# Second tile's SSD projections, running sums and decay work rescheduled among the first PEER unit's jobs, with the PSUM bank plan reordered to match

A Trainium2 kernel in raw Bass, reviewed for correctness before it was run.

## The reference

~~~python
import math
import jax
import jax.numpy as jnp
from jax import lax
import numpy as np
D_MODEL = 1024
BATCH = 1
SEQ = 256
DEPTH = 1
ATTN_HEADS = 8
HEAD_DIM = 64
ATTN_WIDTH = ATTN_HEADS * HEAD_DIM
IDX_HEADS = 8
IDX_DIM = 32
MAX_TOPK_KEYS = 256
Q_BLOCK = 64
SSD_HEADS = 8
SSD_HEAD_DIM = 64
SSD_WIDTH = SSD_HEADS * SSD_HEAD_DIM
SSD_GROUPS = 2
D_STATE = 128
CONV_WIDTH = 4
CHUNK = 128
MIX_WIDTH = ATTN_WIDTH + SSD_WIDTH
PEER_HEADS = 8
N_KEYS = 128
N_EXPERTS = N_KEYS * N_KEYS
PEER_QUERY_DIM = 256
PEER_HALF = PEER_QUERY_DIM // 2
PEER_SUB_TOPK = 16
PEER_TOPK = 16
TOK_BLOCK = 128
ROPE_THETA = 10000.0
LN_EPS = 1e-5
DEEPNORM_ALPHA = (2 * DEPTH) ** 0.25
DEEPNORM_BETA = (8 * DEPTH) ** -0.25
IN_SIZES = (ATTN_WIDTH, ATTN_WIDTH, ATTN_WIDTH, IDX_HEADS * IDX_DIM, IDX_DIM, IDX_HEADS,
            SSD_WIDTH, SSD_WIDTH + 2 * SSD_GROUPS * D_STATE, SSD_HEADS)
IN_WIDTH = sum(IN_SIZES)
SPLIT_POINTS = tuple(sum(IN_SIZES[:i + 1]) for i in range(len(IN_SIZES) - 1))
XBC_WIDTH = SSD_WIDTH + 2 * SSD_GROUPS * D_STATE
kernel_name = "hymba_dsa_ssd_peer_deepnorm"
def layer_norm(x, g, b):
    xf = x.astype(jnp.float32)
    mu = jnp.mean(xf, -1, keepdims=True)
    var = jnp.mean(jnp.square(xf - mu), -1, keepdims=True)
    y = (xf - mu) * lax.rsqrt(var + LN_EPS)
    return (y * g.astype(jnp.float32) + b.astype(jnp.float32)).astype(x.dtype)
def rope(x, positions):
    d = x.shape[-1]
    inv = ROPE_THETA ** (-jnp.arange(0, d, 2, dtype=jnp.float32) / d)
    ang = positions.astype(jnp.float32)[..., None] * inv
    ang = ang.reshape(ang.shape[:2] + (1,) * (x.ndim - 3) + ang.shape[-1:])
    cos = jnp.cos(ang).astype(x.dtype)
    sin = jnp.sin(ang).astype(x.dtype)
    x1, x2 = x[..., : d // 2], x[..., d // 2:]
    return jnp.concatenate([x1 * cos - x2 * sin, x2 * cos + x1 * sin], axis=-1)
def dsa_attention(q, k, v, iq, ik, iw, positions):
    bsz, seq, _ = q.shape
    q = rope(q.reshape(bsz, seq, ATTN_HEADS, HEAD_DIM), positions)
    k = rope(k.reshape(bsz, seq, ATTN_HEADS, HEAD_DIM), positions)
    v = v.reshape(bsz, seq, ATTN_HEADS, HEAD_DIM)
    iq = rope(iq.reshape(bsz, seq, IDX_HEADS, IDX_DIM), positions)
    ik = rope(ik, positions)
    iw = iw * (IDX_HEADS ** -0.5)
    topk = min(MAX_TOPK_KEYS, seq // 4)
    nb = seq // Q_BLOCK
    key_pos = jnp.arange(seq)
    def blockify(a):
        return a.reshape((bsz, nb, Q_BLOCK) + a.shape[2:]).swapaxes(0, 1)
    def one_block(args):
        qb, iqb, iwb, start = args
        t = start + jnp.arange(Q_BLOCK)
        rel = jax.nn.relu(jnp.einsum('bqhd,bsd->bqhs', iqb, ik) * (IDX_DIM ** -0.5))
        score = jnp.einsum('bqh,bqhs->bqs', iwb, rel).astype(jnp.float32)
        causal = key_pos[None, :] <= t[:, None]
        score = jnp.where(causal[None], score, -jnp.inf)
        _, idx = lax.top_k(score, topk)
        kg = jax.vmap(lambda kb, ib: kb[ib])(k, idx)
        vg = jax.vmap(lambda vb, ib: vb[ib])(v, idx)
        logits = jnp.einsum('bqhd,bqkhd->bqhk', qb, kg).astype(jnp.float32) * (HEAD_DIM ** -0.5)
        valid = idx <= t[None, :, None]
        logits = jnp.where(valid[:, :, None, :], logits, -jnp.inf)
        p = jax.nn.softmax(logits, axis=-1).astype(vg.dtype)
        return jnp.einsum('bqhk,bqkhd->bqhd', p, vg)
    starts = jnp.arange(nb, dtype=jnp.int32) * Q_BLOCK
    out = lax.map(one_block, (blockify(q), blockify(iq), blockify(iw), starts))
    return out.swapaxes(0, 1).reshape(bsz, seq, ATTN_WIDTH)
def segsum(a):
    t = a.shape[-1]
    ac = jnp.cumsum(a, axis=-1)
    seg = ac[..., :, None] - ac[..., None, :]
    mask = jnp.tril(jnp.ones((t, t), dtype=bool))
    return jnp.where(mask, seg, -jnp.inf)
def ssd_scan(xs, dt, a, bm, cm):
    bsz, seq, nh, hp = xs.shape
    nc = seq // CHUNK
    rep = nh // bm.shape[2]
    bm = jnp.repeat(bm, rep, axis=2)
    cm = jnp.repeat(cm, rep, axis=2)
    n = bm.shape[-1]
    xc = (xs * dt[..., None]).reshape(bsz, nc, CHUNK, nh, hp)
    bc = bm.reshape(bsz, nc, CHUNK, nh, n)
    cc = cm.reshape(bsz, nc, CHUNK, nh, n)
    ac = (dt * a).reshape(bsz, nc, CHUNK, nh).transpose(0, 3, 1, 2)
    a_cum = jnp.cumsum(ac, axis=-1)
    decay_in = jnp.exp(segsum(ac))
    cb = jnp.einsum('bclhn,bcshn->bhcls', cc, bc)
    y_diag = jnp.einsum('bhcls,bcshp->bclhp', cb * decay_in, xc)
    decay_to_end = jnp.exp(a_cum[..., -1:] - a_cum).transpose(0, 2, 3, 1)
    states = jnp.einsum('bclhn,bclhp->bchpn', bc, xc * decay_to_end[..., None])
    states = jnp.concatenate([jnp.zeros_like(states[:, :1]), states], axis=1)
    chunk_decay = jnp.exp(segsum(jnp.pad(a_cum[..., -1], ((0, 0), (0, 0), (1, 0)))))
    carried = jnp.einsum('bhzc,bchpn->bzhpn', chunk_decay, states)[:, :-1]
    y_off = jnp.einsum('bclhn,bchpn->bclhp', cc, carried) * jnp.exp(a_cum).transpose(0, 2, 3, 1)[..., None]
    return (y_diag + y_off).reshape(bsz, seq, nh, hp)
def ssd_mixer(z, xbc, dt, conv_w, conv_b, dt_bias, a_log, d_skip, norm_w):
    bsz, seq, _ = z.shape
    xbc = lax.conv_general_dilated(
        xbc, conv_w[:, None, :].astype(xbc.dtype), window_strides=(1,),
        padding=[(CONV_WIDTH - 1, 0)], dimension_numbers=('NWC', 'WIO', 'NWC'),
        feature_group_count=XBC_WIDTH) + conv_b.astype(xbc.dtype)
    xbc = jax.nn.silu(xbc).astype(jnp.float32)
    xs = xbc[..., :SSD_WIDTH].reshape(bsz, seq, SSD_HEADS, SSD_HEAD_DIM)
    bm = xbc[..., SSD_WIDTH:SSD_WIDTH + SSD_GROUPS * D_STATE].reshape(bsz, seq, SSD_GROUPS, D_STATE)
    cm = xbc[..., SSD_WIDTH + SSD_GROUPS * D_STATE:].reshape(bsz, seq, SSD_GROUPS, D_STATE)
    dt = jax.nn.softplus(dt.astype(jnp.float32) + dt_bias.astype(jnp.float32))
    a = -jnp.exp(a_log.astype(jnp.float32))
    y = ssd_scan(xs, dt, a, bm, cm) + xs * d_skip.astype(jnp.float32)[:, None]
    y = y.reshape(bsz, seq, SSD_WIDTH) * jax.nn.silu(z.astype(jnp.float32))
    yg = y.reshape(bsz, seq, SSD_GROUPS, SSD_WIDTH // SSD_GROUPS)
    yg = yg * lax.rsqrt(jnp.mean(jnp.square(yg), -1, keepdims=True) + LN_EPS)
    y = yg.reshape(bsz, seq, SSD_WIDTH) * norm_w.astype(jnp.float32)
    return y.astype(z.dtype)
def token_mix(x, positions, w_in, conv_w, conv_b, dt_bias, a_log, d_skip, norm_w, w_out):
    proj = x @ w_in
    q, k, v, iq, ik, iw, z, xbc, dt = jnp.split(proj, SPLIT_POINTS, axis=-1)
    attn = dsa_attention(q, k, v, iq, ik, iw, positions)
    ssd = ssd_mixer(z, xbc, dt, conv_w, conv_b, dt_bias, a_log, d_skip, norm_w)
    return jnp.concatenate([attn, ssd], axis=-1) @ w_out
def peer(h, wq, k1, k2, u, v):
    bsz, seq, dm = h.shape
    xt = h.reshape(-1, dm)
    ntok = xt.shape[0]
    q = (xt @ wq).reshape(ntok, PEER_HEADS, 2, PEER_HALF)
    s1 = jnp.einsum('nhd,kd->nhk', q[:, :, 0], k1).astype(jnp.float32)
    s2 = jnp.einsum('nhd,kd->nhk', q[:, :, 1], k2).astype(jnp.float32)
    v1, i1 = lax.top_k(s1, PEER_SUB_TOPK)
    v2, i2 = lax.top_k(s2, PEER_SUB_TOPK)
    cand = (v1[..., :, None] + v2[..., None, :]).reshape(ntok, PEER_HEADS, -1)
    cidx = (i1[..., :, None] * N_KEYS + i2[..., None, :]).reshape(ntok, PEER_HEADS, -1)
    best, pos = lax.top_k(cand, PEER_TOPK)
    eidx = jnp.take_along_axis(cidx, pos, axis=-1).reshape(ntok, PEER_HEADS * PEER_TOPK)
    gate = jax.nn.softmax(best, axis=-1).reshape(ntok, PEER_HEADS * PEER_TOPK).astype(h.dtype)
    nb = ntok // TOK_BLOCK
    def one_block(args):
        xb, ib, gb = args
        act = jax.nn.gelu(jnp.einsum('td,tkd->tk', xb, u[ib]), approximate=False) * gb
        return jnp.einsum('tk,tkd->td', act, v[ib])
    out = lax.map(one_block, (xt.reshape(nb, TOK_BLOCK, dm),
                              eidx.reshape(nb, TOK_BLOCK, -1),
                              gate.reshape(nb, TOK_BLOCK, -1)))
    return out.reshape(bsz, seq, dm)
def setup_inputs(seed: int = 0) -> dict:
    key = jax.random.key(seed)
    ks = jax.random.split(key, 20)
    f32 = jnp.float32
    x = jax.random.normal(ks[0], (BATCH, SEQ, D_MODEL), f32)
    positions = jnp.broadcast_to(jnp.arange(SEQ, dtype=jnp.int32), (BATCH, SEQ))
    col_scale = jnp.ones((IN_WIDTH,), f32).at[2 * ATTN_WIDTH:3 * ATTN_WIDTH].set(DEEPNORM_BETA)
    w_in = jax.random.normal(ks[1], (DEPTH, D_MODEL, IN_WIDTH), f32) * (D_MODEL ** -0.5) * col_scale
    conv_w = jax.random.normal(ks[2], (DEPTH, CONV_WIDTH, XBC_WIDTH), f32) * (CONV_WIDTH ** -0.5)
    conv_b = 0.02 * jax.random.normal(ks[3], (DEPTH, XBC_WIDTH), f32)
    dt0 = jnp.exp(jax.random.uniform(ks[4], (DEPTH, SSD_HEADS), f32, math.log(1e-3), math.log(1e-1)))
    dt_bias = dt0 + jnp.log(-jnp.expm1(-dt0))
    a_log = jnp.log(jax.random.uniform(ks[5], (DEPTH, SSD_HEADS), f32, 1.0, 16.0))
    d_skip = 1.0 + 0.1 * jax.random.normal(ks[6], (DEPTH, SSD_HEADS), f32)
    ssm_norm_w = 1.0 + 0.02 * jax.random.normal(ks[7], (DEPTH, SSD_WIDTH), f32)
    w_out = jax.random.normal(ks[8], (DEPTH, MIX_WIDTH, D_MODEL), f32) * (MIX_WIDTH ** -0.5) * DEEPNORM_BETA
    ln1_g = 1.0 + 0.02 * jax.random.normal(ks[9], (DEPTH, D_MODEL), f32)
    ln1_b = 0.02 * jax.random.normal(ks[10], (DEPTH, D_MODEL), f32)
    peer_wq = jax.random.normal(ks[11], (DEPTH, D_MODEL, PEER_HEADS * PEER_QUERY_DIM), f32) * (D_MODEL ** -0.5)
    peer_k1 = jax.random.normal(ks[12], (DEPTH, N_KEYS, PEER_HALF), f32) * (PEER_HALF ** -0.5)
    peer_k2 = jax.random.normal(ks[13], (DEPTH, N_KEYS, PEER_HALF), f32) * (PEER_HALF ** -0.5)
    peer_u = jax.random.normal(ks[14], (DEPTH, N_EXPERTS, D_MODEL), f32) * (D_MODEL ** -0.5)
    peer_v = jax.random.normal(ks[15], (DEPTH, N_EXPERTS, D_MODEL), f32) * DEEPNORM_BETA
    ln2_g = 1.0 + 0.02 * jax.random.normal(ks[16], (DEPTH, D_MODEL), f32)
    ln2_b = 0.02 * jax.random.normal(ks[17], (DEPTH, D_MODEL), f32)
    return {"x": x, "positions": positions, "w_in": w_in, "conv_w": conv_w, "conv_b": conv_b,
            "dt_bias": dt_bias, "a_log": a_log, "d_skip": d_skip, "ssm_norm_w": ssm_norm_w,
            "w_out": w_out, "ln1_g": ln1_g, "ln1_b": ln1_b, "peer_wq": peer_wq,
            "peer_k1": peer_k1, "peer_k2": peer_k2, "peer_u": peer_u, "peer_v": peer_v,
            "ln2_g": ln2_g, "ln2_b": ln2_b}
def reference(x, positions, w_in, conv_w, conv_b, dt_bias, a_log, d_skip, ssm_norm_w,
              w_out, ln1_g, ln1_b, peer_wq, peer_k1, peer_k2, peer_u, peer_v, ln2_g, ln2_b):
    for i in range(DEPTH):
        mix = token_mix(x, positions, w_in[i], conv_w[i], conv_b[i], dt_bias[i], a_log[i],
                        d_skip[i], ssm_norm_w[i], w_out[i])
        x = layer_norm(DEEPNORM_ALPHA * x + mix, ln1_g[i], ln1_b[i])
        ffn = peer(x, peer_wq[i], peer_k1[i], peer_k2[i], peer_u[i], peer_v[i])
        x = layer_norm(DEEPNORM_ALPHA * x + ffn, ln2_g[i], ln2_b[i])
    return x
_drawn_inputs = setup_inputs
def setup_inputs(seed=0):
    import zlib
    import numpy as np
    out = dict(_drawn_inputs(seed))
    spreads = {}
    factors = {}
    for name, (base, spread) in spreads.items():
        noise = np.random.default_rng([zlib.crc32(name.encode()), seed]).standard_normal(out[name].shape)
        drawn = base * np.exp(spread * noise) if base else spread * noise
        out[name] = jnp.asarray(drawn.astype(out[name].dtype))
    for name, factor in factors.items():
        out[name] = (out[name] * factor).astype(out[name].dtype)
    return out
~~~

## The kernel before

This version passed the check below.

Parts that the change does not touch are left out, as marked.

~~~python
from contextlib import ExitStack
import concourse.bass as bass
import numpy as np
from concourse import mybir
P = 128
D_MODEL, SEQ = 1024, 256
TILES = SEQ // P
KT = D_MODEL // P
HEADS, HEAD_DIM = 8, 64
ATTN_WIDTH = HEADS * HEAD_DIM
IDX_HEADS, IDX_DIM = 8, 32
TOPK_KEYS = min(256, SEQ // 4)
SSD_HEADS, SSD_WIDTH, GROUPS, CONV_WIDTH = 8, 512, 2, 4
GROUP_HEADS = SSD_HEADS // GROUPS
IDX_COLS = IDX_HEADS * IDX_DIM + IDX_DIM + IDX_HEADS
XBC_WIDTH = SSD_WIDTH + 2 * GROUPS * P
CT = XBC_WIDTH // P
Q0, K0, V0, I0 = 0, ATTN_WIDTH, 2 * ATTN_WIDTH, 3 * ATTN_WIDTH
Z0 = I0 + IDX_COLS
X0 = Z0 + SSD_WIDTH
DT0 = X0 + XBC_WIDTH
PEER_HEADS, N_KEYS, PEER_TOPK = 8, 128, 16
SIDES = 2 * PEER_HEADS
UNITS = TILES * PEER_HEADS
SLOTS = PEER_TOPK
ROPE_THETA, LN_EPS = 10000.0, 1e-5
ALPHA = 2.0 ** 0.25
TWO_PI = 2.0 * np.pi
TWO_PI_HI = 6.28125
TWO_PI_MID = float(np.float32(np.round((TWO_PI - TWO_PI_HI) * 2.0 ** 20) / 2.0 ** 20))
TWO_PI_LO = float(np.float32(TWO_PI - TWO_PI_HI - TWO_PI_MID))
ROUND_MAGIC = 1.5 * 2.0 ** 23
SIN_LIMIT = 3.1415925
NON_CAUSAL, TAKEN, TAKEN_BELOW, NOT_SELECTED = -3.0e38, -3.4e38, -3.2e38, -1.0e30
HALF_FREQS = HEAD_DIM // 2 + IDX_DIM // 2
PSUM_BANKS = 8
def psum_jobs():
    both = range(TILES)
    sums = [[("cum_col", t), ("cum_row", t, 0), ("cum_row", t, 1)] for t in both]
    idx_dots = [[("idx_dot", t, g) for g in range(4)] for t in both]
    logits = [[("logits", t, n) for n in range(4)] for t in both]
    probs = [[("T_p", t, n) for n in range(2 * (t + 1))] for t in both]
    outs = [[("out", t, half) for half in range(2)] for t in both]
    jobs = [("proj_idx", t) for t in both] + [("proj_q", t) for t in both] + [("T_idx", t) for t in both]
    jobs += [("proj_k", 0)] + idx_dots[0] + [("proj_k", 1), ("T_qk", 0, 0), ("T_qk", 1, 0)] + idx_dots[1] + sums[0] + logits[0]
    jobs += [("proj_xbc", 0, 0), ("proj_xbc", 0, 1)] + probs[0] + [("proj_v", 0), ("proj_z", 0), ("cb", 0), ("T_xs", 0), ("pv", 0)]
    jobs += [("T_attn", 0), ("y_diag", 0), ("out", 0, 0), ("T_y", 0), ("out", 0, 1)]
    jobs += [("T_qk", 0, 1), ("T_qk", 1, 1), ("T_b",)] + sums[1] + logits[1][0:2] + [("T_h", 0, 0), ("T_h", 0, 1)] + logits[1][2:4]
    jobs += [("first_q",), ("peer_q", 0, 0), ("first_scores",), ("state",), ("key_scores", 0, 0), ("proj_xbc", 1, 0), ("proj_xbc", 1, 1)] + probs[1] + [("proj_z", 1), ("peer_q", 0, 1)]
    jobs += [("key_scores", 0, 1), ("proj_v", 1), ("pv", 1), ("cb", 1), ("T_xs", 1), ("y_off",), ("T_attn", 1), ("y_diag", 1), ("peer_q", 0, 2)]
    jobs += [("key_scores", 0, 2), ("out", 1, 0), ("out", 1, 1), ("T_y", 1), ("peer_q", 0, 3), ("key_scores", 0, 3)]
    jobs += [("T_h", 1, 0), ("T_h", 1, 1), ("peer_q", 1, 0), ("peer_q", 1, 1), ("key_scores", 1, 0), ("peer_q", 1, 2), ("key_scores", 1, 1)]
    jobs += [("peer_q", 1, 3), ("key_scores", 1, 2), ("key_scores", 1, 3)]
    for h in range(4, PEER_HEADS):
        jobs += [("peer_q", 0, h), ("key_scores", 0, h), ("peer_q", 1, h), ("key_scores", 1, h)]
    return jobs + [("ln2", part) for part in range(4)]
def bank_plan():
    jobs = psum_jobs()
    sums_from = jobs.index(("peer_q", 0, 1))
    place, uses, filled, oldest = {}, {}, [0] * PSUM_BANKS, list(range(PSUM_BANKS))
    for n, job in enumerate(jobs):
        if n == sums_from:
            oldest = [b for b in oldest if b > 1]
        place[job] = oldest.pop(0)
        oldest.append(place[job])
        filled[place[job]] += 1
        uses[job] = filled[place[job]]
    return place, uses, filled
def first_slots():
    start = [10, 11, 12, 13, 14, 15, 1, 10, 11, 12, 13, 5, 14, 15, 0, 1]
    grow = [10, 11, 12, 13, 5, 14, 15, 0, 1, 10, 11, 2, 12, 8, 9, 13]
    ring = [6, 7, 5, 14, 15, 0, 1, 10, 11, 2, 12, 8, 9, 13]
    return start + grow + 2 * ring + ring[:4] + ring[4:] + ring[:4] + [4, 3]
def build_layer(nc, x, x_columns, positions, inv_freq, w_idx, w_in, conv_taps, dt_bias, a_log, d_skip, ssm_norm_w,
                w_out, ln1_g, ln1_b, peer_wq, peer_k1, peer_k2, expert_uv, ln2_g, ln2_b, out):
    f32, i32, u32 = mybir.dt.float32, mybir.dt.int32, mybir.dt.uint32
    ALU, ACT, AX = mybir.AluOpType, mybir.ActivationFunctionType, mybir.AxisListType
    job_bank, job_use, bank_uses = bank_plan()
    early = first_slots()
    EARLY_UNITS = len(early) // SLOTS
    LOOP_FIRST, LOOP_TURNS = PEER_HEADS + 1, 3
    assert LOOP_FIRST + 2 * LOOP_TURNS == UNITS - 1
    LN2_UNIT = 5
    LATE_QUERIES = {4 * 2 + 1 + n: (n % 2, 4 + n // 2) for n in range(2 * (PEER_HEADS - 4))}
    turn = early[-SLOTS:]
    assert len(early) == EARLY_UNITS * SLOTS and sorted(turn) == list(range(SLOTS))
    ctx = ExitStack()
    with ctx:
        def sb(name, words, dtype=f32):
            return ctx.enter_context(nc.sbuf_tensor(name, [P, words], dtype))
        def sem(name):
            return ctx.enter_context(nc.semaphore(name))
        CHUNK, SLOT = KT * 512, 2 * D_MODEL
        arena = sb("arena", SLOTS * SLOT)
        SCRATCH = 0
# ... lines 96 to 103 left out
        def chunk(position, columns=512):
            return view(arena, position * CHUNK, KT, columns)
        logits = view(arena, SCRATCH, HEADS, SEQ)
        RAW_LEN = SEQ + CONV_WIDTH - 1
        xbc_raw = view(arena, SCRATCH + 2048, CT, RAW_LEN)
# ... lines 109 to 123 left out
        x_t = ctx.enter_context(nc.sbuf_tensor("x_t", [P, KT, SEQ], f32))
        h_t = x_t
        HALF_CHUNK = KT * 256
        mix = sb("mix", 1024 + HALF_CHUNK)
        PEER_QS = 4
        peer_q_t = view(mix, 0, PEER_QS, 2, P)
        sum_t = view(mix, 1024, KT, P)
        iq_t, ik_t = view(mix, 2048, 2, SEQ), view(mix, 2560, SEQ)
        rel = [logits, view(mix, 0, HEADS, SEQ)]
        big = sb("big", 4096)
        q_t, k_t, xbc = view(big, 0, 4, SEQ), view(big, 1024, 4, SEQ), view(big, 2048, CT, SEQ)
# ... lines 135 to 146 left out
        keys_t = ctx.enter_context(nc.sbuf_tensor("keys_t", [P, 2, P], f32))
        conv_t = sb("conv_t", (CONV_WIDTH + 1) * CT)
        cb_masked = ctx.enter_context(nc.sbuf_tensor("cb_masked", [P, GROUPS, P], f32))
# ... lines 150 to 153 left out
        select_bias = ctx.enter_context(nc.sbuf_tensor("select_bias", [P, TILES, SEQ], f32))
# ... lines 155 to 169 left out
        top_v = ctx.enter_context(nc.sbuf_tensor("top_v", [P, 2, 16], f32))
        top_i = ctx.enter_context(nc.sbuf_tensor("top_i", [P, 2, 16], u32))
        top_if = ctx.enter_context(nc.sbuf_tensor("top_if", [P, 2, 16], f32))
        best, neg_best = sb("best", 16), sb("neg_best", 1)
        best_pos = sb("best_pos", 16, u32)
        pos_ij = ctx.enter_context(nc.sbuf_tensor("pos_ij", [P, 2, 16], u32))
        pos_ijf = ctx.enter_context(nc.sbuf_tensor("pos_ijf", [P, 2, 16], f32))
        picked = ctx.enter_context(nc.sbuf_tensor("picked", [P, 2, 16], f32))
        iota16 = sb("iota16", 16)
        expert = ctx.enter_context(nc.sbuf_tensor("expert", [P, 2, 16], i32))
        last_rows = ctx.enter_context(nc.sbuf_tensor("last_rows", [P, 2, 2], i32))
        alpha_ident = upper
        gate_e, gate_sum = sb("gate_e", 16), sb("gate_sum", 1)
        gate = ctx.enter_context(nc.sbuf_tensor("gate", [P, 2, 16], f32))
        dots = ctx.enter_context(nc.sbuf_tensor("dots", [P, 2, 16], f32))
        gelu = ctx.enter_context(nc.sbuf_tensor("gelu", [P, 2, 16], f32))
        weight = ctx.enter_context(nc.sbuf_tensor("weight", [P, 2, 16], f32))
        banks = [ctx.enter_context(nc.psum_tensor(f"bank{n}", [P, 512], f32)) for n in range(PSUM_BANKS)]
# ... lines 188 to 218 left out
        SUM_BACK = 6
# ... lines 220 to 253 left out
        def pairs_of(n):
            par, jj = n % 2, n // 2
            return par + 4 * jj, par + 4 * jj + 2
        query_order = [job[1:] for job in job_bank if job[0] == "peer_q"]
        score_order = [job[1:] for job in job_bank if job[0] == "key_scores"]
        def scores_at(u):
            if isinstance(u, int) and u < PEER_HEADS:
                return cb_masked[:, :, :].rearrange("p a b -> p (a b)") if u and u % 2 == 0 else view(mid, 2560, 2 * N_KEYS)
            return big[:, bass.ds(u * 2 * N_KEYS, 2 * N_KEYS)]
        def queries_of(t, h):
            return peer_q_t[:, query_order.index((t, h)) % PEER_QS, :, :]
        def slots_of(u):
            return early[u * SLOTS:(u + 1) * SLOTS] if isinstance(u, int) and u < EARLY_UNITS else turn
# ... lines 267 to 280 left out
        def groups_done(u, g):
            if isinstance(u, int) and u < 2:
                return 8 * u + g + 1
            return 4 * u + 8 + g + 1
        def exp_gate(act, u):
            act.wait_ge(best_ready, u + 1)
            nc.scalar.activation(gate_e[:, :], best[:, :], ACT.Exp, bias=neg_best[:, :],
                                 accum_out=gate_sum[:, :]).then_inc(gate_exp_ready, 1)
        @block.sync
        def _(sp):
# ... lines 291 to 314 left out
            load_head(0)
            wait_job(sp, ("logits", 1, 3))
            load_head(1)
            wait_job(sp, ("proj_v", 1))
# ... lines 319 to 321 left out
            for h in range(4, PEER_HEADS):
                wait_job(sp, ("peer_q", 1, h - 4))
                load_head(h)
            sp.wait_ge(y_ready, TILES)
# ... lines 326 to 334 left out
        def _(pool):
# ... lines 336 to 345 left out
            pool.iota(iota16[:, :], pattern=[[1, 16]], base=0, channel_multiplier=0,
                      allow_small_or_imprecise_dtypes=True).then_inc(consts_ready, 1)
            last_readers = {0: ("pv", 1), 2: ("T_y", 1), 3: ("peer_q", 1, 7), 4: ("peer_q", 1, 6), 5: ("proj_v", 1),
                            6: ("out", 1, 1), 7: ("out", 1, 1), 8: ("out", 1, 0), 9: ("out", 1, 0), 10: ("proj_xbc", 1, 0),
                            11: ("proj_xbc", 1, 0), 12: ("proj_xbc", 1, 1), 13: ("proj_xbc", 1, 1), 14: ("proj_z", 1), 15: ("proj_z", 1)}
            def gather_unit(u, parity, n=SLOTS):
                if isinstance(u, int) and u == 0:
# ... lines 353 to 355 left out
                for j, slot in enumerate(slots_of(u)[:n]):
                    if isinstance(u, int) and u == 0 and j == 8:
                        pool.wait_ge(experts_ready, 1)
                    if isinstance(u, int) and u < EARLY_UNITS:
# ... lines 360 to 362 left out
                        if slot in before:
                            pool.wait_ge(slot_used, len(before) - before[::-1].index(slot))
                        elif slot == 1:
                            pool.wait_ge(conv_ready, 2 * TILES)
# ... lines 367 to 395 left out
        def _(pe):
            mm = nc.tensor.matmul
            def transposes(job, sources):
# ... lines 399 to 401 left out
                last.then_inc(full(job), 1)
            def project(job, name, t, width=512, ks=range(KT)):
                if ks[0] == 0:
                    wait_bank(pe, job)
# ... lines 406 to 410 left out
                if ks[-1] == KT - 1:
                    last.then_inc(full(job), 1)
            def project_xbc(t, n, blocks=range(4)):
                job = ("proj_xbc", t, n)
                if blocks[0] == 0:
                    wait_bank(pe, job)
# ... lines 417 to 422 left out
            def transposed_qk(s, t):
                pe.wait_ge(qk_nat_ready[s], t + 1)
                transposes(("T_qk", s, t), [qk_nat[t][:, s, n * P:(n + 1) * P] for n in range(4)])
            def index_dots(t):
                pe.wait_ge(idx_t_ready, t + 1)
                nk = (t + 1) * P
                for g in range(4):
# ... lines 430 to 435 left out
                    last.then_inc(full(job), 1)
            def running_sums(t):
                job = ("cum_col", t)
                wait_bank(pe, job)
                mm(bank(job)[:, 0:SSD_HEADS], lhsT=upper[:, :], rhs=dta[:, t * SSD_HEADS:(t + 1) * SSD_HEADS],
# ... lines 441 to 449 left out
            def logits_of(t, some=range(4)):
                pe.wait_ge(qk_t_ready, 2 * t + 2)
                nk = (t + 1) * P
                for n in some:
                    job = ("logits", t, n)
                    wait_bank(pe, job)
                    for m, h in enumerate(pairs_of(n)):
# ... lines 457 to 469 left out
            def transposed_probs(t):
                pe.wait_ge(probs_ready, t + 1)
                for n in range(2 * (t + 1)):
                    kb, half = n // 2, n % 2
                    transposes(("T_p", t, n), [logits[:, 4 * half + h, kb * P:(kb + 1) * P] for h in range(4)])
            def attend(t):
                job = ("pv", t)
# ... lines 477 to 512 left out
            def transposed_h(t, half):
                pe.wait_ge(h_ready, 2 * t + half + 1)
                transposes(("T_h", t, half), [x_sb[:, t, k * P:(k + 1) * P] for k in range(4 * half, 4 * half + 4)])
            def queries(t, h):
                job = ("peer_q", t, h)
                pe.wait_ge(w_in_sem[f"wq{h}"], 16)
                for n in range(2):
                    job = ("first_q",) if (t, h, n) == (0, 0, 0) else ("peer_q", t, h)
                    if n == 0 or (t, h) == (0, 0):
                        wait_bank(pe, job)
# ... lines 523 to 529 left out
            def carry_state():
                job = ("state",)
                pe.wait_ge(b_nat_ready, 1)
                wait_bank(pe, job)
# ... lines 534 to 538 left out
            def scores_of_keys(t, h):
                job = ("key_scores", t, h)
                if (t, h) == (0, 0):
                    job = ("first_scores",)
                    pe.wait_ge(first_side_taken, 1)
                    wait_bank(pe, job)
                    mm(bank(job)[:, 0:P], lhsT=queries_of(0, 0)[:, 0, :], rhs=keys_t[:, 0, :], start=True, stop=True).then_inc(full(job), 1)
                    carry_state()
                job, sides = ("key_scores", t, h), range((t, h) == (0, 0), 2)
                pe.wait_ge(peer_q_ready, query_order.index((t, h)) + 1)
                wait_bank(pe, job)
                for n in sides:
# ... lines 551 to 595 left out
            ATTN, SSD = range(0, 4), range(4, 8)
            pe.wait_ge(consts_ready, 4)
            for t in range(TILES):
                project(("proj_idx", t), "idx", t, IDX_COLS + SSD_HEADS)
            pe.wait_ge(w_in_sem["q"], 32)
            for t in range(TILES):
                project(("proj_q", t), "q", t)
            for t in range(TILES):
                pe.wait_ge(idx_nat_ready, t + 1)
                transposes(("T_idx", t), [idx_nat[:, t, n * P:(n + 1) * P] for n in range(3)])
            pe.wait_ge(keys_in, 3 * 16)
            pe.wait_ge(w_in_sem["k"], 16)
            project(("proj_k", 0), "k", 0)
            index_dots(0)
            project(("proj_k", 1), "k", 1)
            transposed_qk(0, 0)
            transposed_qk(1, 0)
            index_dots(1)
            pe.wait_ge(dta_ready, 1)
            running_sums(0)
            logits_of(0)
            for n in range(2):
                pe.wait_ge(w_in_sem[f"xbc{n}"], 16)
                project_xbc(0, n)
            transposed_probs(0)
            pe.wait_ge(w_in_sem["v"], 16)
            project(("proj_v", 0), "v", 0)
            pe.wait_ge(w_in_sem["z"], 16)
            project(("proj_z", 0), "z", 0, ks=range(0, 2))
            pe.wait_ge(silu_ready, 2)
            cb_and_xs(0)
            attend(0)
            project(("proj_z", 0), "z", 0, ks=range(2, 6))
            transposed_attention(0)
            y_diagonal(0)
            project(("proj_z", 0), "z", 0, ks=range(6, KT))
            project_out(0, 0, ATTN)
            transposed_y(0)
            project_out(0, 1, ATTN)
            for half in range(2):
                project_out(0, half, SSD)
            transposed_qk(0, 1)
            transposed_qk(1, 1)
            transposes(("T_b",), [xbc[:, 4 + g, 0:P] for g in range(GROUPS)])
            running_sums(1)
            logits_of(1, range(0, 2))
            transposed_h(0, 0)
            transposed_h(0, 1)
            logits_of(1, range(2, 4))
            queries(0, 0)
            scores_of_keys(0, 0)
            project_xbc(1, 0)
            project_xbc(1, 1)
            transposed_probs(1)
            project(("proj_z", 1), "z", 1)
            for n in range(2):
                pe.wait_ge(bank_free[n], bank_uses[n])
            sum_group(0, 0)
            queries(0, 1)
            scores_of_keys(0, 1)
            project(("proj_v", 1), "v", 1, ks=range(0, 4))
            sum_group(0, 1)
            project(("proj_v", 1), "v", 1, ks=range(4, KT))
            sum_group(0, 2)
            attend(1)
            pe.wait_ge(silu_ready, 4)
            cb_and_xs(1)
            job = ("y_off",)
            pe.wait_ge(state_ready, 1)
            wait_bank(pe, job)
            for g in range(GROUPS):
                last = mm(bank(job)[:, g * 256:(g + 1) * 256], lhsT=xbc[:, 6 + g, P:SEQ],
                          rhs=state_t[:, g * 256:(g + 1) * 256], start=True, stop=True)
            last.then_inc(full(job), 1)
            sum_group(0, 3)
            transposed_attention(1)
            y_diagonal(1)
            queries(0, 2)
            sum_group(0, 4)
            scores_of_keys(0, 2)
            project_out(1, 0, ATTN)
            sum_group(0, 5)
            project_out(1, 1, ATTN)
            transposed_y(1)
            sum_group(0, 6)
            project_out(1, 0, SSD)
            sum_group(0, 7)
            sum_group(1, 0)
            project_out(1, 1, SSD)
# ... lines 685 to 731 left out
        def _(act):
# ... lines 733 to 769 left out
            def take_qk(s, t):
                job, now = ("T_qk", s, t), slice(t * P, (t + 1) * P)
                wait_job(act, job)
                run((q_t, k_t)[s][:, :, now], bank_view(job, 4, P), ACT.Copy).then_inc(free(job), 1)
# ... lines 774 to 777 left out
            def take_xbc(t, n):
                job, now = ("proj_xbc", t, n), slice(t * P, (t + 1) * P)
                wait_job(act, job)
                run(xbc_raw[:, 4 * n:4 * n + 4, CONV_WIDTH - 1 + t * P:CONV_WIDTH - 1 + (t + 1) * P], bank_view(job, 4, P), ACT.Copy)
# ... lines 782 to 791 left out
            def silu_z(t):
                job = ("proj_z", t)
                wait_job(act, job)
                run(z_silu[:, t, :], bank(job)[:, :], ACT.Silu).then_inc(free(job), 1)
                act.wait_ge(free(job), use(job))
                act.sem_inc(z_ready, 1)
            def take_v(t):
# ... lines 799 to 802 left out
                act.sem_inc(v_ready, 1)
            def exp_decay(t):
                act.wait_ge(decay_arg_ready, t + 1)
                if t == 0:
# ... lines 807 to 810 left out
            def exp_logits(t):
                nk = (t + 1) * P
                act.wait_ge(logits_ready, t + 1)
                for h in range(HEADS):
                    last = run(logits[:, h, 0:nk], logits[:, h, 0:nk], ACT.Exp, bias=row_max[:, h:h + 1],
                               accum_out=row_sum[:, t * HEADS + h:t * HEADS + h + 1])
                last.then_inc(probs_ready, 1)
# ... lines 818 to 838 left out
            def take_b():
                job = ("T_b",)
                wait_job(act, job)
                run(b_nat, bank_view(job, GROUPS, P), ACT.Copy).then_inc(free(job), 1)
                act.wait_ge(free(job), use(job))
                act.sem_inc(b_nat_ready, 1)
            def take_state():
                job = ("state",)
                wait_job(act, job)
                run(state_t, bank(job)[:, :], ACT.Copy).then_inc(free(job), 1)
                act.wait_ge(free(job), use(job))
                act.sem_inc(state_ready, 1)
            def take_h(t):
                for half in range(2):
                    job = ("T_h", t, half)
                    wait_job(act, job)
                    run(h_t[:, 4 * half:4 * half + 4, t * P:(t + 1) * P], bank_view(job, 4, P), ACT.Copy).then_inc(free(job), 1)
                    act.wait_ge(free(job), use(job))
                    act.sem_inc(h_t_ready, 1)
            def take_queries(t, h):
                job = ("peer_q", t, h)
                n = query_order.index((t, h))
                if n >= PEER_QS:
                    wait_job(act, ("key_scores", *query_order[n - PEER_QS]))
                wait_job(act, job)
                run(queries_of(t, h), bank_view(job, 2, P), ACT.Copy).then_inc(free(job), 1)
                act.wait_ge(free(job), use(job))
                act.sem_inc(peer_q_ready, 1)
            def take_scores(t, h):
                job = ("key_scores", t, h)
                wait_job(act, job)
                run(scores_at(t * PEER_HEADS + h), bank_view(job, 2 * N_KEYS), ACT.Copy).then_inc(free(job), 1)
                act.wait_ge(free(job), use(job))
                act.sem_inc(scores_ready, 1)
            def weigh_slots(u, parity, g):
                last, group = isinstance(u, int) and u == UNITS - 1, slot_groups(u)[g]
                part = slice(group[0], group[-1] + 1)
# ... lines 876 to 905 left out
            def weigh_unit(u, parity):
                last = isinstance(u, int) and u == UNITS - 1
                if not last:
                    exp_gate(act, u + 1)
                for g in range(len(slot_groups(u))):
                    weigh_slots(u, parity, g)
                    if last and g == 1:
                        copy_sum(TILES - 1)
# ... lines 914 to 917 left out
            take_index_dots(0)
            take_qk(0, 0)
            take_qk(1, 0)
            take_index_dots(1)
            exp_decay(0)
            exp_logits(0)
            act.wait_ge(keys_in, 3 * 16)
            act.wait_ge(scratch_roped, 1)
            take_xbc(0, 0)
            silu_xbc(0, 0)
            take_xbc(0, 1)
            take_probs(0)
            silu_xbc(0, 1)
            take_v(0)
            take_mixed("T_attn", 0, attn_t_ready, 0)
            silu_z(0)
            root_of_squares(0)
            take_mixed("T_y", 4, y_t_ready, 0)
            take_qk(0, 1)
            take_qk(1, 1)
            take_b()
            root_of_variance(0)
            take_h(0)
            job = ("first_q",)
            wait_job(act, job)
            run(queries_of(0, 0)[:, 0, :], bank(job)[:, 0:P], ACT.Copy).then_inc(free(job), 1)
            act.wait_ge(free(job), use(job))
            act.sem_inc(first_side_taken, 1)
            job = ("peer_q", 0, 0)
            wait_job(act, job)
            run(queries_of(0, 0)[:, 1, :], bank(job)[:, P:2 * P], ACT.Copy).then_inc(free(job), 1)
            act.wait_ge(free(job), use(job))
            act.sem_inc(peer_q_ready, 1)
            wait_job(act, ("out", 0, 1))
            exp_decay(1)
            take_state()
            take_xbc(1, 0)
            exp_logits(1)
            exp_gate(act, 0)
            take_xbc(1, 1)
            take_probs(1)
            weigh_slots(0, 0, 0)
            silu_z(1)
            silu_xbc(1, 0)
            silu_xbc(1, 1)
            take_queries(0, 1)
            take_scores(0, 1)
            weigh_slots(0, 0, 1)
            weigh_slots(0, 0, 2)
            take_v(1)
            exp_gate(act, 1)
            weigh_slots(0, 0, 3)
            take_mixed("T_attn", 0, attn_t_ready, 1)
            weigh_slots(0, 0, 4)
            take_queries(0, 2)
            root_of_squares(1)
            take_scores(0, 2)
            weigh_slots(0, 0, 5)
            weigh_slots(0, 0, 6)
            take_mixed("T_y", 4, y_t_ready, 1)
            exp_gate(act, 2)
            weigh_slots(0, 0, 7)
            weigh_slots(1, 1, 0)
            weigh_slots(1, 1, 1)
            weigh_slots(1, 1, 2)
            root_of_variance(1)
            weigh_slots(1, 1, 3)
            take_queries(0, 3)
            weigh_slots(1, 1, 4)
            take_scores(0, 3)
            take_h(1)
            weigh_slots(1, 1, 5)
            take_queries(1, 0)
            weigh_slots(1, 1, 6)
            take_queries(1, 1)
            take_scores(1, 0)
            weigh_slots(1, 1, 7)
            take_queries(1, 2)
            take_scores(1, 1)
            for u in range(2, PEER_HEADS - 1):
                exp_gate(act, u + 1)
                for g in range(4):
                    weigh_slots(u, u % 2, g)
                    if (u, g) == (2, 0):
                        take_queries(1, 3)
                        take_scores(1, 2)
                    if (u, g) == (2, 1):
                        take_scores(1, 3)
                    if 4 * u + g - 1 in LATE_QUERIES:
                        take_scores(*LATE_QUERIES[4 * u + g - 1])
                    if 4 * u + g in LATE_QUERIES:
                        take_queries(*LATE_QUERIES[4 * u + g])
                    if u == LN2_UNIT:
                        take_ln2(g)
            act.wait_ge(decay_masked, TILES)
            run(alpha_ident[:, :], ident[:, :], ACT.Copy, scale=ALPHA).then_inc(alpha_ready, 1)
            for u in range(PEER_HEADS - 1, LOOP_FIRST):
                weigh_unit(u, u % 2)
            with act.Fori(0, LOOP_TURNS) as i:
# ... lines 1017 to 1021 left out
        def _(dve):
# ... lines 1023 to 1069 left out
            IQ, IK = IDX_HEADS * IDX_DIM, IDX_DIM
# ... lines 1071 to 1120 left out
            def convolve(t, n):
# ... lines 1122 to 1128 left out
                ins.then_inc(conv_ready, 1)
            def decay_argument(t):
                mine = slice(t * SSD_HEADS, (t + 1) * SSD_HEADS)
                job = ("cum_col", t)
                wait_job(dve, job)
                link(copy(cum[:, mine], bank(job)[:, 0:SSD_HEADS]))
# ... lines 1135 to 1149 left out
            def take_logits(t):
# ... lines 1151 to 1153 left out
                for n in range(4):
                    job = ("logits", t, n)
                    wait_job(dve, job)
                    h = pairs_of(n)[0]
                    stt(logits[:, h:h + 3:2, 0:nk], bank_view(job, 2, nk), HEAD_DIM ** -0.5,
                        select_bias[:, t, 0:nk].unsqueeze(1).broadcast_to([P, 2, nk]), ALU.mult, ALU.add).then_inc(free(job), 1)
                    dve.wait_ge(free(job), use(job))
                if t == 0:
                    take_row_max(0)
            def take_row_max(t):
                nk = (t + 1) * P
                link(nc.vector.tensor_reduce(row_max[:, :], logits[:, :, 0:nk], AX.X, ALU.max))
                ts(row_max[:, :], row_max[:, :], -1.0, None, ALU.mult).then_inc(logits_ready, 1)
            def source_side(t):
# ... lines 1168 to 1251 left out
                spread(t, n, done)
            def add_mixed(t, half, part):
                job = ("out", t, half)
                wait_job(dve, job)
                stt(x_sb[:, t, part], x_sb[:, t, part], ALPHA, bank(job)[:, :], ALU.mult, ALU.add).then_inc(free(job), 1)
                dve.wait_ge(free(job), use(job))
            rope_qk(0, 0)
            rope_qk(0, 1)
            dve.wait_ge(keys_in, 3 * 16)
            rope_qk(1, 0)
            sum_scores(0)
            select_keys(0, range(0, 2))
            rope_qk(1, 1)
            select_keys(0, range(2, TOPK_KEYS // 8))
            dve.sem_inc(scratch_roped, 1)
            link(nc.vector.memset(xbc_raw[:, :, 0:CONV_WIDTH - 1], 0.0))
            decay_argument(0)
            take_logits(0)
            sum_scores(1)
            convolve(0, 0)
            select_keys(1, range(0, 3))
            convolve(0, 1)
            select_keys(1, range(3, 5))
            source_side(0)
            take_attention(0)
            select_keys(1, range(5, 7))
            dve.wait_ge(ln1_in, 3 * 16)
            take_ssd(0)
            scale_ssd(0)
            select_keys(1, range(7, TOPK_KEYS // 8))
            dve.wait_ge(x_in, 16)
            for half in range(2):
                half_stats(0, half)
            normalise(0, 0, h_ready)
            decay_argument(1)
            take_logits(1)
            dve.sem_inc(searches, 1)
            def route_sides(u):
                first = isinstance(u, int) and u == 0
                if first:
                    halves_of = [bank(("first_scores",))[:, 0:P], bank(("key_scores", 0, 0))[:, P:2 * P]]
                    wait_job(dve, ("first_scores",))
                elif isinstance(u, int):
                    sides = scores_at(u).rearrange("p (s k) -> p s k", s=2)
                    halves_of = [sides[:, s, :] for s in range(2)]
                else:
                    sides = side_scores
                    halves_of = [sides[:, s, :] for s in range(2)]
                    link(copy(sides.rearrange("p a b -> p (a b)"), scores_at(u)))
                dve.sem_inc(searches, 1)
                for s in range(2):
                    if first and s == 1:
                        wait_job(dve, ("key_scores", 0, 0))
                        dve.sem_inc(searches, 1)
                    ins = nc.vector.max(top_v[:, s, 0:8], halves_of[s])
                link_to_search(ins)
                for s in range(2):
                    nc.vector.max_index(top_i[:, s, 0:8], top_v[:, s, 0:8], halves_of[s])
                for s in range(2):
                    ins = nc.vector.match_replace(side_rest[:, s, :], top_v[:, s, 0:8], halves_of[s], TAKEN)
                link_to_search(ins)
                if first:
                    dve.sem_inc(free(("first_scores",)), 1)
                    dve.sem_inc(free(("key_scores", 0, 0)), 1)
                    dve.sem_inc(scores_ready, 1)
                for s in range(2):
                    ins = nc.vector.max(top_v[:, s, 8:16], side_rest[:, s, :])
                link_to_search(ins)
                for s in range(2):
# ... lines 1321 to 1335 left out
            def route_first_pairs():
# ... lines 1337 to 1350 left out
                name_experts(0, range(8, 16)).then_inc(experts_ready, 1)
            def route_pairs(parity):
                link(tt(cand, top_v[:, 0, :].unsqueeze(2).broadcast_to([P, 16, 16]),
                        top_v[:, 1, :].unsqueeze(1).broadcast_to([P, 16, 16]), ALU.add))
# ... lines 1355 to 1376 left out
                for j in slot_groups(u)[g]:
                    slot = slots_of(u)[j]
                    dve.wait_ge(rows_in[slot], 16 * fills(u, j))
                    rows = arena[:, slot * SLOT:slot * SLOT + D_MODEL]
                    ins = stt(rows, x_rows[:, bass.ds(tile * D_MODEL, D_MODEL)], 1.0, rows,
                              ALU.mult, ALU.mult, accum_out=dots[:, parity, j:j + 1])
                ins.then_inc(dots_ready, 1)
            def dot_unit(u, tile, parity):
                last = isinstance(u, int) and u == UNITS - 1
                if not last:
                    route_sides(u + 1)
                    route_pairs(1 - parity)
                crossing = isinstance(u, int) and u == PEER_HEADS
                for g in range(len(slot_groups(u))):
                    dot_slots(u, tile, parity, g)
                    if g == 0 and not last:
                        finish_gate(u + 1, 1 - parity)
                    if crossing and g == 1:
                        sum_stats(0, 0)
                    if crossing and g == 2:
                        sum_stats(0, 1)
                        dve.wait_ge(ln2_ready, 4)
                        centre(0, summed=True)
                if crossing:
                    spread(0, TILES, result_ready)
            def scores_in(t, h):
                dve.wait_ge(scores_ready, score_order.index((t, h)) + 1)
            route_sides(0)
            route_first_pairs()
            finish_gate(0, 0)
            convolve(1, 0)
            dot_slots(0, 0, 0, 0)
            convolve(1, 1)
            dot_slots(0, 0, 0, 1)
            scores_in(0, 1)
            route_sides(1)
            dot_slots(0, 0, 0, 2)
            route_pairs(1)
            dot_slots(0, 0, 0, 3)
            take_attention(1)
            source_side(1)
            dot_slots(0, 0, 0, 4)
            take_ssd(1)
            dot_slots(0, 0, 0, 5)
            scale_ssd(1)
            finish_gate(1, 1)
            scores_in(0, 2)
            route_sides(2)
            dot_slots(0, 0, 0, 6)
            dot_slots(0, 0, 0, 7)
            route_pairs(0)
            dot_slots(1, 0, 1, 0)
            dot_slots(1, 0, 1, 1)
            dot_slots(1, 0, 1, 2)
            for half in range(2):
                half_stats(1, half)
            centre(1)
            dot_slots(1, 0, 1, 3)
            spread(1, 1, h_ready)
            finish_gate(2, 0)
            for g in range(4, 8):
                dot_slots(1, 0, 1, g)
            dve.wait_ge(h_ready, 2 * TILES)
            dve.sem_inc(ln1_done, 1)
            for u in range(2, LOOP_FIRST):
                scores_in((u + 1) // PEER_HEADS, (u + 1) % PEER_HEADS)
                before = count[0]
                dot_unit(u, u // PEER_HEADS, u % 2)
                if u < PEER_HEADS:
                    per_unit = count[0] - before + 1
            dve.wait_ge(scores_ready, len(score_order))
            base = count[1]
            with dve.Fori(0, LOOP_TURNS) as i:
                for n in range(2):
                    count[1] = base + i * 2 * per_unit
                    dot_unit(2 * i + LOOP_FIRST + n, 1, (LOOP_FIRST + n) % 2)
            count[1] = base + (LOOP_TURNS - 1) * 2 * per_unit
            for part in range(2):
                ins = ts(last_rows[:, :, part], expert[:, 1, SLOTS - 2:], 2.0, float(part), ALU.mult, ALU.add)
            ins.then_inc(last_rows_ready, 1)
            dot_unit(UNITS - 1, TILES - 1, 1)
            for half in range(2):
                sum_stats(TILES - 1, half)
            normalise(TILES - 1, 2 * TILES - 1, result_ready, summed=True)
def kernel(**inputs):
    import concourse.bacc as bacc
    from concourse.bass_utils import run_bass_kernel_spmd
    row = lambda name: np.ascontiguousarray(np.asarray(inputs[name])[0])
# ... lines 1465 to 1480 left out
    args = [nc.dram_tensor(f"in_{n}", a.shape, mybir.dt.from_np(a.dtype), kind="ExternalInput").ap() for n, a in arrays.items()]
    out = nc.dram_tensor("out", (SEQ, D_MODEL), mybir.dt.float32, kind="ExternalOutput").ap()
# ... lines 1483 to 1486 left out
~~~

## The change

The change shortens the stretch between the first tile's LayerNorm and the first expert gathers. The second tile's running sums and decay work move off that path, to after the `z` projection. One block of the `xbc` projection is pulled forward to fill TensorE's wait for the normalised rows, and its other three blocks follow the first key scores. The job list, the point where banks 0 and 1 leave the rotation, and the ScalarE and VectorE orders are adjusted to the new sequence. Some routing and gate work also moves later, between dot groups.

~~~diff
--- before.py
+++ after.py
@@ -44,10 +44,10 @@
     jobs = [("proj_idx", t) for t in both] + [("proj_q", t) for t in both] + [("T_idx", t) for t in both]
     jobs += [("proj_k", 0)] + idx_dots[0] + [("proj_k", 1), ("T_qk", 0, 0), ("T_qk", 1, 0)] + idx_dots[1] + sums[0] + logits[0]
     jobs += [("proj_xbc", 0, 0), ("proj_xbc", 0, 1)] + probs[0] + [("proj_v", 0), ("proj_z", 0), ("cb", 0), ("T_xs", 0), ("pv", 0)]
     jobs += [("T_attn", 0), ("y_diag", 0), ("out", 0, 0), ("T_y", 0), ("out", 0, 1)]
-    jobs += [("T_qk", 0, 1), ("T_qk", 1, 1), ("T_b",)] + sums[1] + logits[1][0:2] + [("T_h", 0, 0), ("T_h", 0, 1)] + logits[1][2:4]
-    jobs += [("first_q",), ("peer_q", 0, 0), ("first_scores",), ("state",), ("key_scores", 0, 0), ("proj_xbc", 1, 0), ("proj_xbc", 1, 1)] + probs[1] + [("proj_z", 1), ("peer_q", 0, 1)]
+    jobs += [("T_qk", 0, 1), ("T_qk", 1, 1), ("T_b",)] + logits[1][0:2] + [("proj_xbc", 1, 0), ("T_h", 0, 0), ("T_h", 0, 1)] + logits[1][2:4]
+    jobs += [("first_q",), ("peer_q", 0, 0), ("first_scores",), ("state",), ("key_scores", 0, 0), ("proj_xbc", 1, 1)] + [("proj_z", 1)] + sums[1] + probs[1] + [("peer_q", 0, 1)]
     jobs += [("key_scores", 0, 1), ("proj_v", 1), ("pv", 1), ("cb", 1), ("T_xs", 1), ("y_off",), ("T_attn", 1), ("y_diag", 1), ("peer_q", 0, 2)]
     jobs += [("key_scores", 0, 2), ("out", 1, 0), ("out", 1, 1), ("T_y", 1), ("peer_q", 0, 3), ("key_scores", 0, 3)]
     jobs += [("T_h", 1, 0), ("T_h", 1, 1), ("peer_q", 1, 0), ("peer_q", 1, 1), ("key_scores", 1, 0), ("peer_q", 1, 2), ("key_scores", 1, 1)]
     jobs += [("peer_q", 1, 3), ("key_scores", 1, 2), ("key_scores", 1, 3)]
@@ -55,9 +55,9 @@
         jobs += [("peer_q", 0, h), ("key_scores", 0, h), ("peer_q", 1, h), ("key_scores", 1, h)]
     return jobs + [("ln2", part) for part in range(4)]
 def bank_plan():
     jobs = psum_jobs()
-    sums_from = jobs.index(("peer_q", 0, 1))
+    sums_from = jobs.index(("cum_col", 1))
     place, uses, filled, oldest = {}, {}, [0] * PSUM_BANKS, list(range(PSUM_BANKS))
     for n, job in enumerate(jobs):
         if n == sums_from:
             oldest = [b for b in oldest if b > 1]
@@ -636,19 +636,20 @@
                 project_out(0, half, SSD)
             transposed_qk(0, 1)
             transposed_qk(1, 1)
             transposes(("T_b",), [xbc[:, 4 + g, 0:P] for g in range(GROUPS)])
-            running_sums(1)
             logits_of(1, range(0, 2))
+            project_xbc(1, 0, range(0, 1))
             transposed_h(0, 0)
             transposed_h(0, 1)
             logits_of(1, range(2, 4))
             queries(0, 0)
             scores_of_keys(0, 0)
-            project_xbc(1, 0)
+            project_xbc(1, 0, range(1, 4))
             project_xbc(1, 1)
+            project(("proj_z", 1), "z", 1)
+            running_sums(1)
             transposed_probs(1)
-            project(("proj_z", 1), "z", 1)
             for n in range(2):
                 pe.wait_ge(bank_free[n], bank_uses[n])
             sum_group(0, 0)
             queries(0, 1)
@@ -948,16 +949,16 @@
             run(queries_of(0, 0)[:, 1, :], bank(job)[:, P:2 * P], ACT.Copy).then_inc(free(job), 1)
             act.wait_ge(free(job), use(job))
             act.sem_inc(peer_q_ready, 1)
             wait_job(act, ("out", 0, 1))
-            exp_decay(1)
             take_state()
             take_xbc(1, 0)
             exp_logits(1)
             exp_gate(act, 0)
             take_xbc(1, 1)
+            weigh_slots(0, 0, 0)
             take_probs(1)
-            weigh_slots(0, 0, 0)
+            exp_decay(1)
             silu_z(1)
             silu_xbc(1, 0)
             silu_xbc(1, 1)
             take_queries(0, 1)
@@ -974,12 +975,12 @@
             take_scores(0, 2)
             weigh_slots(0, 0, 5)
             weigh_slots(0, 0, 6)
             take_mixed("T_y", 4, y_t_ready, 1)
-            exp_gate(act, 2)
             weigh_slots(0, 0, 7)
             weigh_slots(1, 1, 0)
             weigh_slots(1, 1, 1)
+            exp_gate(act, 2)
             weigh_slots(1, 1, 2)
             root_of_variance(1)
             weigh_slots(1, 1, 3)
             take_queries(0, 3)
@@ -1282,9 +1283,8 @@
             dve.wait_ge(x_in, 16)
             for half in range(2):
                 half_stats(0, half)
             normalise(0, 0, h_ready)
-            decay_argument(1)
             take_logits(1)
             dve.sem_inc(searches, 1)
             def route_sides(u):
                 first = isinstance(u, int) and u == 0
@@ -1407,8 +1407,9 @@
             convolve(1, 0)
             dot_slots(0, 0, 0, 0)
             convolve(1, 1)
             dot_slots(0, 0, 0, 1)
+            decay_argument(1)
             scores_in(0, 1)
             route_sides(1)
             dot_slots(0, 0, 0, 2)
             route_pairs(1)
@@ -1423,11 +1424,11 @@
             scores_in(0, 2)
             route_sides(2)
             dot_slots(0, 0, 0, 6)
             dot_slots(0, 0, 0, 7)
-            route_pairs(0)
             dot_slots(1, 0, 1, 0)
             dot_slots(1, 0, 1, 1)
+            route_pairs(0)
             dot_slots(1, 0, 1, 2)
             for half in range(2):
                 half_stats(1, half)
             centre(1)
~~~

## The check

The check is the build for the chip, then a run in the instruction-level simulator with its race detector on. The run must end, and the outputs must be finite and agree with the reference within bounds. The ways it can end:

A. it passes
B. a data race: two accesses to the same memory (SBUF, PSUM or DRAM) that nothing orders, a PSUM bank conflict among them
C. a semaphore race: a wait that different increments can meet, or an increment or clear that is not ordered with a wait and can change what the wait sees
D. deadlock or hang: instructions wait on each other for ever, whether the build finds the cycle, the simulator stops, or the run times out
E. NaN or inf turns up in an output or on the way
F. wrong values: finite, but they differ from the reference by more than the check allows
G. a read of memory that was never written or still holds another tile's data, or an access out of bounds
H. the build refuses the kernel: no space, an operand or instruction that the hardware rules do not allow, or a check of the builder such as low-precision accumulation
I. the chip stops the program with an error

## The review, before the run

**Bank rotation, recomputed.** Before `sums_from`, `place[job] = oldest.pop(0)` followed by `append` gives bank = index mod 8. The new list up to `T_b` is unchanged, and `T_b` has index 41.

| Index | Job | Bank |
|---|---|---|
| 42, 43 | logits(1,0), logits(1,1) | 2, 3 |
| 44 | proj_xbc(1,0) | 4 |
| 45, 46 | T_h(0,0), T_h(0,1) | 5, 6 |
| 47, 48 | logits(1,2), logits(1,3) | 7, 0 |
| 49, 50, 51 | first_q, peer_q(0,0), first_scores | 1, 2, 3 |
| 52 | state | 4 |
| 53, 54, 55 | key_scores(0,0), proj_xbc(1,1), proj_z(1) | 5, 6, 7 |
| 56 to 58 | cum_col, cum_row, cum_row | 2, 3, 4 |

`proj_xbc(1,0)` and `state` are exactly eight jobs apart, so they are consecutive tenants of bank 4. Bank 4 holds indices 4, 12, 20, 28, 36, 44 and 52, so `use(proj_xbc(1,0))` is 6 and `use(state)` is 7.

**Least trusted place: the split projection.** TensorE now issues, in order:
1. `project_xbc(1, 0, range(0, 1))`, which takes bank 4 and fills one block.
2. Both `transposed_h`, `logits_of(1, range(2, 4))` and `queries(0, 0)`.
3. `scores_of_keys(0, 0)`, which calls `carry_state()` between `first_scores` and `key_scores`.
4. `project_xbc(1, 0, range(1, 4))`, which finishes bank 4.

`carry_state` executes `wait_bank(pe, job)` for `state`. The definition is left out. The consumers' `act.wait_ge(free(job), use(job))` after their own increment shows that `free` counts completed tenancies. The wait must therefore be for `bank_free[4]` to reach 6, one below `use(state)`.

Only five frees can have happened by then. The sixth comes from `take_xbc(1, 0)`, after `wait_job(act, job)` for the completed projection. Its last three blocks stand behind the blocked wait in TensorE's own program. TensorE waits for itself through ScalarE.

ScalarE closes a second cycle. It runs `take_state()` before `take_xbc(1, 0)`, so it waits for bank 4's seventh fill before it can give the sixth free. Even if `project_xbc` signalled full after block 0, ScalarE would still sit in `take_state`. VectorE then stops in `route_sides(0)` at `wait_job(dve, ("key_scores", 0, 0))`, and no experts are named.

The old order did not have this. `proj_xbc(1,0)` was index 56 on bank 0, issued whole after `state`.

**Reached before the stop and found safe.**
- `logits(1,0)` and `logits(1,1)` hold banks 2 and 3 until `take_logits(1)`. That call follows `normalise(0, 0, h_ready)`, which needs neither bank, so `peer_q(0,0)` and `first_scores` get theirs.
- Banks 7 and 0 for `logits(1,2)` and `logits(1,3)` are freed by `take_qk(0, 1)` and `take_qk(1, 1)`. Bank 1 for `first_q` is freed by `take_b`.
- `h_t = x_t`: `take_h(0)` writes the columns of tile 0, while the early `xbc` block belongs to tile 1.
- Dropping `decay_argument(1)` before `take_logits(1)` loses no ordering over `logits`. `take_logits(1)` still waits for logits matmuls that TensorE issues after `transposed_probs(0)`.

**Later parts, not reached.**
- `sums_from` at `cum_col(1)` removes banks 0 and 1 after `logits(1,3)` and `first_q`. The `bank_free[n]`, `bank_uses[n]` waits agree with that.
- `T_p(1,3)` reuses bank 2 behind `cum_col(1)`, freed in `decay_argument(1)` after two dot groups.
- The two moves match.

No numerics, dtypes or shapes change. An earlier data race is unlikely, since every new neighbour in a bank is still guarded by the same waits. Those waits are what lock up.

Chances: A 2, B 1, C 1, D 93, E 0.5, F 1, G 0.5, H 0.5, I 0.5.

Forecast: D

## The result

The version deadlocked.

~~~text
DeadlockException: Deadlock detected!
simulate(): machine quiescent with 14 timeline(s) still parked — deadlock:
  core 0 I-119: parked on SemWait { wait: SyncWait { sync_type: semaphore, id: 189, ant_name: Some("first_experts"), wait_mode: sem_ge_imm, wait_value: Some(1), wait_reg: None }, receive_overhead_ns: 8 }
  core 0 I-1484: parked on DeviceAcquire { device: Engine { engine: PE, component: WAIT_STAGE }, role: OTHER, parts: DeviceParts { mask: 65535, mode: 0 } }
  core 0 I-1484: parked on SemWait { wait: SyncWait { sync_type: semaphore, id: 112, ant_name: Some("bank_free4"), wait_mode: sem_ge_imm, wait_value: Some(6), wait_reg: None }, receive_overhead_ns: 29 }
  core 0 I-1485: parked on DeviceAcquire { device: Engine { engine: PE, component: WAIT_STAGE }, role: OTHER, parts: DeviceParts { mask: 65535, mode: 0 } }
  core 0 I-1487: parked on DeviceAcquire { device: Engine { engine: PE, component: WAIT_STAGE }, role: OTHER, parts: DeviceParts { mask: 65535, mode: 0 } }
  core 0 I-3965: parked on SemWait { wait: SyncWait { sync_type: semaphore, id: 104, ant_name: Some("bank_full4"), wait_mode: sem_ge_imm, wait_value: Some(7), wait_reg: None }, receive_overhead_ns: 8 }
  core 0 I-3967: parked on DeviceAcquire { device: Engine { engine: Activation, component: WAIT_STAGE }, role: OTHER, parts: DeviceParts { mask: 65535, mode: 0 } }
  core 0 I-5303: parked on SemWait { wait: SyncWait { sync_type: semaphore, id: 105, ant_name: Some("bank_full5"), wait_mode: sem_ge_imm, wait_value: Some(7), wait_reg: None }, receive_overhead_ns: 11 }
  core 0 I-81: parked on SemWait { wait: SyncWait { sync_type: semaphore, id: 105, ant_name: Some("bank_full5"), wait_mode: sem_ge_imm, wait_value: Some(9), wait_reg: None }, receive_overhead_ns: 0 }
  Core 0: PE waits for ACT, ACT waits for PE.
  The program has branches, so an instruction said to be still to come may never run.
  Core 0: PE is stuck at I-1484 (Matmult, kernel.py:536): bank_free4 (Sem112) is 5 and must be >= 6. ACT I-3965 (Activation, kernel.py:849) would add 1, but ACT is stuck at it; 10 more instructions would add to it.
  Core 0: ACT is stuck at I-3965 (Activation, kernel.py:849): bank_full4 (Sem104) is 5 and must be >= 7. PE I-1485 (Matmult, kernel.py:536) would add 1, but comes 1 instruction after I-1484, where PE is stuck; 10 more instructions would add to it.
  Core 0: PL is stuck at I-119 (EventSemaphore, just before kernel.py:372): first_experts (Sem189) is 0 and must be >= 1. DVE I-5342 (TensorScalarPtr, kernel.py:1335) would add 1, but comes 28 instructions after I-5303, where DVE is stuck.
[cut]
~~~

## The repair

A later version passed the same check. Against the failing version:

~~~diff
--- before.py
+++ after.py
@@ -39,20 +39,20 @@
     sums = [[("cum_col", t), ("cum_row", t, 0), ("cum_row", t, 1)] for t in both]
     idx_dots = [[("idx_dot", t, g) for g in range(4)] for t in both]
     logits = [[("logits", t, n) for n in range(4)] for t in both]
     probs = [[("T_p", t, n) for n in range(2 * (t + 1))] for t in both]
     outs = [[("out", t, half) for half in range(2)] for t in both]
     jobs = [("proj_idx", t) for t in both] + [("proj_q", t) for t in both] + [("T_idx", t) for t in both]
     jobs += [("proj_k", 0)] + idx_dots[0] + [("proj_k", 1), ("T_qk", 0, 0), ("T_qk", 1, 0)] + idx_dots[1] + sums[0] + logits[0]
     jobs += [("proj_xbc", 0, 0), ("proj_xbc", 0, 1)] + probs[0] + [("proj_v", 0), ("proj_z", 0), ("cb", 0), ("T_xs", 0), ("pv", 0)]
     jobs += [("T_attn", 0), ("y_diag", 0), ("out", 0, 0), ("T_y", 0), ("out", 0, 1)]
-    jobs += [("T_qk", 0, 1), ("T_qk", 1, 1), ("T_b",)] + logits[1][0:2] + [("proj_xbc", 1, 0), ("T_h", 0, 0), ("T_h", 0, 1)] + logits[1][2:4]
-    jobs += [("first_q",), ("peer_q", 0, 0), ("first_scores",), ("state",), ("key_scores", 0, 0), ("proj_xbc", 1, 1)] + [("proj_z", 1)] + sums[1] + probs[1] + [("peer_q", 0, 1)]
+    jobs += [("T_qk", 0, 1), ("T_qk", 1, 1), ("T_b",)] + logits[1][0:2] + [("T_h", 0, 0), ("T_h", 0, 1)] + logits[1][2:4]
+    jobs += [("first_q",), ("proj_xbc", 1, 0), ("peer_q", 0, 0), ("first_scores",), ("state",), ("key_scores", 0, 0), ("proj_xbc", 1, 1)] + [("proj_z", 1)] + sums[1] + probs[1] + [("peer_q", 0, 1)]
     jobs += [("key_scores", 0, 1), ("proj_v", 1), ("pv", 1), ("cb", 1), ("T_xs", 1), ("y_off",), ("T_attn", 1), ("y_diag", 1), ("peer_q", 0, 2)]
     jobs += [("key_scores", 0, 2), ("out", 1, 0), ("out", 1, 1), ("T_y", 1), ("peer_q", 0, 3), ("key_scores", 0, 3)]
     jobs += [("T_h", 1, 0), ("T_h", 1, 1), ("peer_q", 1, 0), ("peer_q", 1, 1), ("key_scores", 1, 0), ("peer_q", 1, 2), ("key_scores", 1, 1)]
     jobs += [("peer_q", 1, 3), ("key_scores", 1, 2), ("key_scores", 1, 3)]
     for h in range(4, PEER_HEADS):
         jobs += [("peer_q", 0, h), ("key_scores", 0, h), ("peer_q", 1, h), ("key_scores", 1, h)]
     return jobs + [("ln2", part) for part in range(4)]
 def bank_plan():
     jobs = psum_jobs()
@@ -950,21 +950,21 @@
             act.wait_ge(free(job), use(job))
             act.sem_inc(peer_q_ready, 1)
             wait_job(act, ("out", 0, 1))
             take_state()
             take_xbc(1, 0)
             exp_logits(1)
             exp_gate(act, 0)
             take_xbc(1, 1)
             weigh_slots(0, 0, 0)
+            silu_z(1)
             take_probs(1)
             exp_decay(1)
-            silu_z(1)
             silu_xbc(1, 0)
             silu_xbc(1, 1)
             take_queries(0, 1)
             take_scores(0, 1)
             weigh_slots(0, 0, 1)
             weigh_slots(0, 0, 2)
             take_v(1)
             exp_gate(act, 1)
             weigh_slots(0, 0, 3)
~~~

## Which parts matter

Each of these was run through the same check:

- only the part of the repair at lines 48 to 49 (from `jobs += [("T_qk", 0, 1), ("T_qk", 1, 1), ("T_b",)] + logits[1][0:2] + `) of the failing version: deadlocked, as before
- only the part of the repair at lines 959 to 961 (from `take_probs(1)`) of the failing version: deadlocked, as before

## Why

**Where the jobs sit.** In the failing version `T_b` has index 41, so `proj_xbc(1,0)` has 44 and `state` has 52. Until `sums_from` a job's bank is its index mod 8, which puts both in bank 4 as its sixth and seventh tenants.

**Code order on TensorE.** First comes `project_xbc(1, 0, range(0, 1))`, one block of four. Later comes `scores_of_keys(0, 0)`, which calls `carry_state()`. After it comes `project_xbc(1, 0, range(1, 4))`, which completes the projection.

**Code order on ScalarE.** `take_state()` comes first and `take_xbc(1, 0)` right after it.

**The cycle.** TensorE in `carry_state` is the waiter. It needs `bank_free4` at 6, and the plan has `take_xbc(1, 0)` give that sixth free. ScalarE stands one call earlier, in `take_state()`, whose own free the tool names as the next increment, and needs `bank_full4` at 7.

The tool shows exactly these values. TensorE is stuck at kernel.py:536 with "bank_free4 (Sem112) is 5 and must be >= 6". ScalarE is stuck at kernel.py:849 with "bank_full4 (Sem104) is 5 and must be >= 7". The 5 also shows that the partial projection had not signalled full; its last three blocks lie behind the blocked wait.

The other parked engines follow. VectorE waits for `bank_full5` at 7, which is `key_scores(0,0)`. GpSimd waits for `first_experts`, which VectorE has yet to give.

**The repair, job list.** `proj_xbc(1,0)` moves to index 49, bank 1, whose previous tenant is `T_b`. `take_b()` frees that bank before `take_h(0)`. TensorE's order is unchanged, and the projection can stay partly filled because `state`, still in bank 4, now follows `T_h(0,0)`. This removes the reported cycle.

**The repair, ScalarE order.** That part alone still deadlocked, and so did the job-list part alone, so both are needed. The version holds a second cycle.

At `cum_col(1)`, index 56, banks 0 and 1 leave the rotation. Six banks remain, in the order 2 to 7. The three sums take 2, 3, 4, and `T_p(1,0)` to `T_p(1,3)` take 5, 6, 7, 2. Bank 7's previous tenant is `proj_z(1)`, index 55. The repaired list leaves these places unchanged.

On TensorE `proj_z(1)` is issued before `transposed_probs(1)`. On ScalarE the failing order is `take_probs(1)`, `exp_decay(1)`, `silu_z(1)`. So TensorE at `T_p(1,2)` waits for the free that `silu_z(1)` gives.

Moving `silu_z(1)` ahead of `take_probs(1)` cuts this. In the passing version before the change the four `T_p` jobs preceded `proj_z(1)`, so the old ScalarE order was safe there.

**Cure or silence.** Both parts remove real cycles; no wait is weakened. They pass in the repaired version, so none of them needed undoing.

**Not settled.** The messages of the two partial runs are not printed, so the stop on bank 7 is arithmetic. The body of `take_probs` is left out; that it waits for all four `T_p` jobs before returning is inferred. Moving `take_xbc(1, 0)` ahead of `take_state()` would not free TensorE, whose remaining blocks still follow its own wait (not run).

## On a chip

It would hang on a chip too: the engines run separate instruction streams that meet only at semaphores, and these waits can never be met. The Trainium skill's page "Debugging Trainium Hangs" names an unsatisfiable set of semaphore waits as a cause of kernel hangs; no chip run is shown.

## The review in hindsight

The letter and the first cycle were right. The step that decided it was recomputing the rotation and finding `proj_xbc(1,0)` and `state` eight jobs apart in bank 4, then setting that beside TensorE's order. The predicted counts, `bank_free[4]` at five against six and a seventh fill awaited in `take_state()`, are those in the tool's text. VectorE's stop at `key_scores(0,0)` came out as well.

There is one real flaw. Under "Later parts, not reached" the review says "`T_p(1,3)` reuses bank 2 behind `cum_col(1)`" and calls that not cyclic. That claim about bank 2 is not what failed, but the review reports on one of the four `T_p` jobs, and its table ended at the running sums.

Three more entries would have put `T_p(1,2)` in bank 7 behind `proj_z(1)`. The ScalarE lines `take_probs(1)`, `exp_decay(1)`, `silu_z(1)` then show that the free comes after the take that needs it. A reader who repaired only bank 4 on the strength of this review would still have met a deadlock, as the run of that part alone shows.

## What to carry to other kernels

When a work order changes over rotating PSUM banks, recompute every bank's consecutive tenants and find who frees the earlier one. Check that this free does not stand, in any engine's order, behind something that needs the later tenant. A job split in two holds its bank over everything issued between the halves, so no later tenant of that bank may fall there. Carry the table past the first cycle and past any point where the rotation shrinks: here a second deadlock lay behind the first, and curing either alone still hung.
